# A change to a kernel

A Trainium2 kernel in Tile. Each change is traced through the code before it is run; then its result is given, and at the end why.

## The inputs

From the reference program:

~~~python
D_MODEL = 2048
BATCH = 1
SEQ = 256
DEPTH = 2
PLE_DIM = 256
D_FF = 4 * D_MODEL
N_EVEN = (DEPTH + 1) // 2
N_ODD = DEPTH // 2
NORM_EPS = 1e-6
POOL_WINDOWS = (2, 4, 8, 16)
POOL_GROUP = D_MODEL // 16
POOL_WIDTH = POOL_GROUP * len(POOL_WINDOWS)
GLA_HEADS = 4
GLA_WIDTH = D_MODEL - POOL_WIDTH
GLA_DV = GLA_WIDTH // GLA_HEADS
GLA_DK = GLA_DV // 2
GLA_QK = GLA_HEADS * GLA_DK
GLA_GATE_RANK = 16
GLA_TAU = 16.0
GLA_CHUNK = 64
EVEN_SPLITS = (POOL_WIDTH, POOL_WIDTH + GLA_QK, POOL_WIDTH + 2 * GLA_QK,
               POOL_WIDTH + 2 * GLA_QK + GLA_WIDTH, POOL_WIDTH + 2 * GLA_QK + 2 * GLA_WIDTH)
EVEN_IN = POOL_WIDTH + 2 * GLA_QK + 2 * GLA_WIDTH + GLA_GATE_RANK
EVEN_MIX = POOL_WIDTH + GLA_WIDTH
RWKV_HEAD = 64
RWKV_WIDTH = D_MODEL // 2
RWKV_HEADS = RWKV_WIDTH // RWKV_HEAD
RWKV_DECAY_RANK = 64
RWKV_A_RANK = 64
RWKV_GATE_RANK = 160
RWKV_IN = 3 * RWKV_WIDTH + RWKV_DECAY_RANK + RWKV_A_RANK + RWKV_GATE_RANK
RWKV_LN_EPS = 64e-5
DIL_HEAD = 128
~~~

The reference program's inputs, by name, type and shape:

~~~text
x: float32 [1, 256, 2048]
p: float32 [2, 1, 256, 256]
norm_mix_pre: float32 [2, 2048]
norm_mix_post: float32 [2, 2048]
norm_ffn_pre: float32 [2, 2048]
norm_ffn_post: float32 [2, 2048]
ev_w_in: float32 [1, 2048, 5136]
ev_w_out: float32 [1, 2048, 2048]
pool_w: float32 [1, 4, 128, 128]
pool_scale: float32 [1, 512]
gla_gate_w2: float32 [1, 16, 768]
gla_gate_b: float32 [1, 768]
gla_norm: float32 [1, 384]
od_w_in: float32 [1, 2048, 6432]
od_w_out: float32 [1, 2048, 2048]
rwkv_mu: float32 [1, 3360]
rwkv_w0: float32 [1, 1024]
rwkv_w2: float32 [1, 64, 1024]
rwkv_a0: float32 [1, 1024]
rwkv_a2: float32 [1, 64, 1024]
rwkv_g2: float32 [1, 160, 1024]
rwkv_k_k: float32 [1, 1024]
rwkv_k_a: float32 [1, 1024]
rwkv_r_k: float32 [1, 16, 64]
rwkv_ln_w: float32 [1, 1024]
rwkv_ln_b: float32 [1, 1024]
ffn_up: float32 [2, 2048, 8192]
ffn_down: float32 [2, 8192, 2048]
ple_proj: float32 [2, 256, 2048]
ple_gate: float32 [2, 2048, 2048]
ple_norm: float32 [2, 2048]
~~~

## The kernel

This version passes the check below. Parts that the changes do not touch are left out, as marked.

~~~python
import math
from contextlib import ExitStack
import numpy as np
import concourse.bass as bass
import concourse.tile as tile
from concourse import mybir
F32 = mybir.dt.float32
F32R = mybir.dt.float32r
U8 = mybir.dt.uint8
AF = mybir.ActivationFunctionType
ALU = mybir.AluOpType
# ... lines 12 to 17 stand in the diff
FF = 8192
EPS = 1e-6
LN_EPS = 64e-5
KAPPA = math.exp(-0.5)
WINDOWS = (2, 4, 8, 16)
DILS = ((128, 1), (512, 4), (2048, 16))
LEVELS = (64, 32, 16, 8, 4, 2, 1)
VECS = {}
NVEC = 0
for _name, _n in (("mix_pre", 32), ("ffn_pre", 32), ("ple", 32), ("pool_scale", 4), ("gate_b", 6),
                  ("mu_l", 3), ("mu_r", 8), ("mu_k", 8), ("mu_v", 8), ("w0", 8), ("a0", 8),
                  ("k_k", 8), ("k_a", 8), ("r_k", 8), ("ln_w", 8), ("ln_b", 8)):
# ... lines 30 to 33 left out
for _name, _n in (("ident", 128), ("band", 4 * 384), ("mask_g", 128), ("ones", 128), ("ones64", 128),
                  ("pick", 62), ("eye32", 1024), ("reset", 256), ("cos", 128), ("sin", 128), ("lnw", 384),
# ... lines 36 to 38 left out
def constants():
# ... lines 40 to 42 left out
    out["ident"] = np.eye(P, dtype=np.float32)
    band = np.zeros((P, 4, 384), np.float32)
    for g, w in enumerate(WINDOWS):
        full = np.zeros((S, S), np.float32)
        for tt in range(S):
# ... lines 48 to 59 left out
    out["eye32"] = np.broadcast_to(np.eye(32).reshape(1, -1), (P, 1024))
    out["ones"] = same.astype(np.float32)
    out["ones64"] = same.astype(np.float32) / 64
    out["reset"] = np.broadcast_to((t % 64 != 0).astype(np.float32), (P, S))
    inv = (10000.0 ** (-np.arange(64, dtype=np.float32) / np.float32(64))).astype(np.float32)
    ang = t.astype(np.float32)[:, None] * inv[None, :]
# ... lines 66 to 70 left out
        w += (dist >= 0) & (dist % dil == 0) & (dist <= win)
    lnw = np.where(w > 0, np.log(np.maximum(w, 1)), -1e30).astype(np.float32)
    out["lnw"] = np.concatenate([lnw[:128, :128], lnw[128:]], 1)
    gla = np.zeros((P, 8, P))
    for n, m in enumerate(LEVELS):
        blk = (i[:, None] // (2 * m)) == (i[None, :] // (2 * m))
        gla[:, n] = blk & (i[:, None] % (2 * m) < m) & (i[None, :] % (2 * m) >= m)
# ... lines 78 to 83 stand in the diff
        self.parts, self.taps = parts, taps or {}
        pool = lambda name, bufs, **kw: ctx.enter_context(tc.tile_pool(name=name, bufs=bufs, **kw))
        self.const = pool("const", 1)
        self.keep = pool("keep", 1)
        self.wr, self.wh, self.wl = pool("wr", 4), pool("wh", 3), pool("wl", 3)
        self.tp = pool("tp", 18)
        self.acc = pool("acc", ACB, space=PSUM)
        self.mp = pool("mp", MPB, space=PSUM)
        self.dl = pool("dl", DLB, space=PSUM)
        self.small = pool("small", 3)
        self.junk = pool("junk", 2)
        self.rbp = pool("rbp", 1)
        nc = self.nc
        self.vec = self.const.tile([P, NVEC], F32, name="vec")
        nc.sync.dma_start(out=self.vec, in_=a["vec"])
        self.ident = self.const.tile([P, P], F32, name="ident")
        nc.sync.dma_start(out=self.ident, in_=self.cst("ident"))
        self.one = self.const.tile([P, P], F32, name="one")
        nc.vector.memset(self.one, 1.0)
        self.eps = self.const.tile([P, 2], F32, name="eps")
        nc.vector.memset(self.eps[:, 0:1], EPS)
        nc.vector.memset(self.eps[:, 1:2], LN_EPS)
        self.x = [[self.keep.tile([P, 512], F32, name=f"x{tt}{c}") for c in range(4)] for tt in range(2)]
        self.ls = None
        self.load_x(0)
        self.pre = None
        if parts is None or parts[0] != "even":
            for c in range(1, 4):
                self.load_x(c)
    def load_x(self, c):
        for tt in range(2):
            self.nc.sync.dma_start(out=self.x[tt][c], in_=self.a["x"][tt * P:(tt + 1) * P, c * 512:(c + 1) * 512])
    def layer(self, i):
        if self.ls is not None:
# ... lines 118 to 120 left out
        lp = self.ls.enter_context(self.tc.tile_pool(name=f"ls{i}", bufs=1))
# ... lines 122 to 124 left out
        for k in range(2):
            ps = self.mp.tile([P, 512], F32, name="mp")
            for tt in range(2):
                nc.tensor.transpose(ps[:, tt * P:(tt + 1) * P], pin[:, tt, k * P:(k + 1) * P], self.ident)
            self.pT.append(self.newT())
# ... lines 130 to 132 left out
    def embed(self, i, upto):
        for c in range(self.pp_done, upto):
            self.bform(self.a["ple_proj"][i], self.pT, c * 512, 512,
                       lambda tt, ps: self.nc.scalar.copy(out=self.pp[tt][c], in_=ps))
# ... lines 137 to 140 left out
    def mask(self, out, name):
# ... lines 142 to 145 left out
    def v(self, name, i):
        o, n = VECS[name]
        assert i < n
        return self.vec[:, o + i:o + i + 1]
# ... lines 150 to 160 left out
        nc.scalar.copy(out=hi[:, :w], in_=raw[:, :w])
        nc.vector.tensor_tensor(out=lo[:, :w], in0=raw[:, :w], in1=hi[:, :w].bitcast(F32), op=ALU.subtract)
        return (hi[:, :w].rearrange("p (a n) -> p a n", n=n), lo[:, :w].rearrange("p (a n) -> p a n", n=n))
    def split(self, ps, hi, lo, scale=None):
# ... lines 165 to 174 left out
    def bform_g(self, w, xT, c0, n, sink, pre=()):
        nc = self.nc
        kts = len(xT)
        per = max(1, 1024 // n)
        ps = [self.acc.tile([P, 512], F32, name="acc") for _ in range(2)]
        k = 0
        while k < kts:
            a = min(per, kts - k)
            wh, wl = pre[k // per] if k // per < len(pre) else self.load_b(w, k, a, c0, n)
            for j in range(a):
                xh, xl = xT[k + j]
                first, last = k + j == 0, k + j == kts - 1
                for tt in range(2):
                    t = slice(tt * P, (tt + 1) * P)
                    nc.tensor.matmul(ps[tt][:, :n], xh[:, t], wh[:, j], start=first, stop=False)
                    nc.tensor.matmul(ps[tt][:, :n], xh[:, t], wl[:, j], start=False, stop=False)
                    nc.tensor.matmul(ps[tt][:, :n], xl[:, t], wh[:, j], start=False, stop=last)
                    if last:
                        sink(tt, ps[tt][:, :n])
                    yield 3 * n / 2400
            k += a
    def load_b(self, w, k, a, c0, n):
        return self.load(w[k * P:(k + a) * P, c0:c0 + n].rearrange("(a p) n -> p a n", p=P))
    def bform(self, *args, **kw):
        for _ in self.bform_g(*args, **kw):
            pass
    def aform_g(self, w, xT, c0, ps):
        nc = self.nc
        kts = len(xT)
        for k in range(0, kts, 8):
            wh, wl = self.load(w[k * P:(k + 8) * P, c0:c0 + P].rearrange("(a p) n -> p a n", p=P))
            for j in range(8):
                xh, xl = xT[k + j]
                nc.tensor.matmul(ps, wh[:, j], xh, start=k + j == 0, stop=False)
                nc.tensor.matmul(ps, wh[:, j], xl, start=False, stop=False)
                nc.tensor.matmul(ps, wl[:, j], xh, start=False, stop=k + j == kts - 1)
                yield 3 * S / 2400
    def aform(self, *args):
        for _ in self.aform_g(*args):
            pass
    def rstd(self, ssq, n, eps=0):
        nc = self.nc
        r = self.small.tile(list(ssq.shape), F32, name="rstd")
        nc.scalar.activation(out=r, in_=ssq, func=AF.Sqrt, bias=self.eps[:ssq.shape[0], eps:eps + 1], scale=1.0 / n)
        nc.vector.reciprocal(out=r, in_=r)
        return r
    def xT(self, gain):
# ... lines 222 to 224 left out
            ps = self.mp.tile([P, 512], F32, name="mp")
# ... lines 226 to 263 left out
    def ffn(self, i):
        nc, tc, a = self.nc, self.tc, self.a
        self.layer(i)
        xT = self.xT(lambda k: self.v("ffn_pre", i * KT + k))
        self.embed(i, 2)
        with ExitStack() as st:
# ... lines 270 to 292 left out
            def do_down(b, hT):
                for c in range(4):
                    def sink(tt, ps):
# ... lines 296 to 315 left out
    def ple(self, i):
        nc, tc, a = self.nc, self.tc, self.a
        self.layer(i)
        xT = self.xT(lambda k: self.v("ple", i * KT + k))
        self.embed(i, 4)
        with ExitStack() as st:
# ... lines 322 to 324 left out
            for c in range(4):
                def sink(tt, ps):
# ... lines 327 to 338 left out
        ps = self.mp.tile([P, 512], F32, name="mp")
        for tt in range(2):
# ... lines 341 to 344 left out
        nc.scalar.copy(out=rb, in_=ps[:, :S])
        return r, rb
    def even(self):
        nc, tc, a = self.nc, self.tc, self.a
        H, DK, DV = 4, 192, 384
# ... lines 350 to 354 left out
        xT = self.xT(lambda k: self.v("mix_pre", k))
        with ExitStack() as st:
            cp = st.enter_context(tc.tile_pool(name="ev_c", bufs=1))
# ... lines 358 to 384 left out
            ps = self.mp.tile([P, 512], F32, name="mp")
# ... lines 386 to 391 left out
                ps = self.mp.tile([P, 512], F32, name="mp")
# ... lines 393 to 406 left out
            qT, kT = big(), big()
# ... lines 408 to 428 left out
            def scores(left, right, jt, it):
                ps = self.mp.tile([P, 512], F32, name="mp")
                for h in range(H):
                    for e, (lh, j) in enumerate(left[h]):
                        nc.tensor.matmul(ps[:, h * P:(h + 1) * P], lh[:, jt * P:(jt + 1) * P],
                                         right[:, j * S + it * P:j * S + (it + 1) * P], start=e == 0, stop=e == 1)
                return ps.rearrange("p (h i) -> p h i", i=P)
            def level(m):
                t = big()
                bv = bsum.rearrange("p (a two m) -> p a two m", two=2, m=m)
                tv = t.rearrange("p (a two m) -> p a two m", two=2, m=m)
# ... lines 440 to 449 left out
            for n in range(8):
                lk, rq = (kT, qT) if n == 7 else (level(LEVELS[n]),) * 2
                lh = halves(lk, n)
# ... lines 453 to 463 left out
                ps = self.mp.tile([P, 512], F32, name="mp")
# ... lines 465 to 470 left out
                ps = self.mp.tile([P, 512], F32, name="mp")
# ... lines 472 to 475 left out
            for c in range(3):
                self.bform(w, xT, VV + 512 * c, 512,
                           lambda tt, ps: nc.scalar.mul(out=vv[tt][:, 512 * c:512 * (c + 1)], in_=ps,
                                                        mul=r[:, tt:tt + 1]))
# ... lines 480 to 482 left out
            for h in range(H):
                for tt in range(2):
                    ps = self.mp.tile([P, 512], F32, name="mp")
                    hs = slice(h * DV, (h + 1) * DV)
                    if tt == 0:
                        nc.tensor.matmul(ps[:, :DV], att[:, 0, h], vv[0][:, hs], start=True, stop=True)
                    else:
                        nc.tensor.matmul(ps[:, :DV], att[:, 2, h], vv[0][:, hs], start=True, stop=False)
                        nc.tensor.matmul(ps[:, :DV], att[:, 1, h], vv[1][:, hs], start=False, stop=True)
                    ssq = self.small.tile([P, 1], F32, name="ssq1")
                    nc.scalar.activation(out=oo[tt][:, hs], in_=ps[:, :DV], func=AF.Square, accum_out=ssq)
                    ro = self.rstd(ssq, DV)
                    nc.vector.scalar_tensor_tensor(out=oo[tt][:, hs], in0=ps[:, :DV], scalar=ro, in1=gn,
                                                   op0=ALU.mult, op1=ALU.mult)
            for tt in range(2):
                self.tap(f"oo{tt}", oo[tt])
            for h in range(H):
                hs = slice(h * DV, (h + 1) * DV)
                def sink(tt, ps):
                    sg = sp.tile([P, DV], F32, name="sg")
                    gate(sg, ps, tt)
                    nc.vector.tensor_tensor(out=oo[tt][:, hs], in0=oo[tt][:, hs], in1=sg, op=ALU.mult)
                if h < 3:
                    self.bform(w, xT, GO + h * DV, DV, sink)
                else:
                    for tt in range(2):
                        nc.vector.tensor_tensor(out=oo[tt][:, hs], in0=oo[tt][:, hs], in1=sg3[tt], op=ALU.mult)
                for j in range(3):
                    ps = self.mp.tile([P, 512], F32, name="mp")
                    cs = slice((3 * h + j) * P, (3 * h + j + 1) * P)
                    for tt in range(2):
                        nc.tensor.transpose(ps[:, tt * P:(tt + 1) * P], oo[tt][:, cs], self.ident)
# ... lines 515 to 517 left out
    def odd(self):
        nc, tc, a = self.nc, self.tc, self.a
        R0, K0, V0, L0, Q0 = 0, 1024, 2048, 3072, 3360
        w = a["od_w_in"]
        MU_R, MU_K, MU_V = 3, 11, 19
        xT = self.xT(lambda k: self.v("mix_pre", KT + k))
        rstd, rb = self.rows(self.x_ms())
        xs = nc.dram_tensor("x_spill", (8, P, 512), F32).ap()
        for tt in range(2):
            for c in range(4):
                nc.sync.dma_start(out=xs[4 * tt + c], in_=self.x[tt][c])
        co, dout = ([self.x[e][j // 2][:, (j % 2) * S:(j % 2 + 1) * S] for j in range(8)] for e in range(2))
        sc = nc.dram_tensor("rwkv_ops", (8, P, 5, S), F32).ap()
        ch = lambda t: t.rearrange("p (c t) -> p c t", t=64)
        mp = lambda: self.mp.tile([P, 512], F32, name="mp")
        H = [slice(64 * h, 64 * h + 64) for h in range(2)]
        mul = lambda o, x, y: nc.vector.tensor_tensor(out=o, in0=x, in1=y, op=ALU.mult)
        with ExitStack() as st:
            opened = lambda name, bufs, s=st: s.enter_context(tc.tile_pool(name=name, bufs=bufs))
            cp = opened("od_c", 1)
            zp = opened("od_z", 1)
# ... lines 539 to 542 left out
            mask = const(cp, "mask_g").rearrange("p (o t) -> p o t", o=2)
            ones, ones64 = const(cp, "ones"), const(cp, "ones64")
            L_all = cp.tile([P, 32, 64], F32, name="L_all")
            E_all = cp.tile([P, 32, 32], F32, name="E_all")
# ... lines 547 to 549 left out
            nc.vector.tensor_scalar(out=omu, in0=self.vec[:, m0:m0 + 27], scalar1=-1.0, scalar2=1.0,
                                    op0=ALU.mult, op1=ALU.add)
            o = VECS["k_a"][0]
            oka = cp.tile([P, 8], F32, name="oka")
            nc.vector.tensor_scalar(out=oka, in0=self.vec[:, o:o + 8], scalar1=-1.0, scalar2=1.0,
                                    op0=ALU.mult, op1=ALU.add)
            o = VECS["w0"][0]
            wa0 = cp.tile([P, 16], F32, name="wa0")
            nc.vector.tensor_scalar(out=wa0, in0=self.vec[:, o:o + 16], scalar1=0.5, scalar2=None, op0=ALU.mult)
            def shift(z, i, out):
                n = z.shape[0]
                nc.scalar.mul(out=out, in_=z, mul=omu[:n, i:i + 1])
                nc.vector.scalar_tensor_tensor(out=out[:, 1:], in0=z[:, :S - 1], scalar=self.vec[:n, m0 + i:m0 + i + 1],
# ... lines 563 to 575 stand in the diff
                pa = opened("od_a", 1, sa)
                p8 = opened("od_a8", 8, sa)
                p2 = opened("od_a2", 2, sa)
                reset = const(pa, "reset")
                pick = const(pa, "pick")
# ... lines 581 to 603 stand in the diff
                    nc.tensor.matmul(ps[:, S:512], w2a2[:, pc], la, start=True, stop=True)
                    cs = p2.tile([P, S], F32, name="cs")
                    sigmoid(cs, ps[:, :S], wa0[:, p:p + 1])
                    nc.vector.tensor_tensor_scan(out=cs, data0=reset, data1=cs, initial=0.0, op0=ALU.mult, op1=ALU.add)
                    nc.scalar.activation(out=e1s[p], in_=cs, func=AF.Exp, scale=-KAPPA)
# ... lines 609 to 633 stand in the diff
                                                   op0=ALU.mult, op1=ALU.mult)
                    nc.vector.scalar_tensor_tensor(out=ar[:, :, 0, 1:], in0=ch(kk)[:, :, 1:], scalar=-1.0,
                                                   in1=ch(e1)[:, :, :63], op0=ALU.mult, op1=ALU.mult)
                    nc.vector.tensor_scalar(out=ar[:, :, 0, 0], in0=ch(kk)[:, :, 0], scalar1=-1.0, scalar2=None,
                                            op0=ALU.mult)
                    mul(bv, kk, ra)
                    mul(bv, bv, e2)
                    nc.vector.tensor_scalar(out=ra, in0=ra, scalar1=self.v("k_a", p), scalar2=oka[:, p:p + 1],
# ... lines 642 to 662 stand in the diff
            nc.sync.dma_start(out=g2[:, 0], in_=a["rwkv_g2"][0:128, :])
# ... lines 664 to 692 stand in the diff
                Ab, Rb, Tb, Bb, Kb, Vb = BD[p % 2]
                e, m = EB[p % 2], MB[p % 2]
                ar = c2.tile([P, 4, 2, 64], F32, name="ar")
                nc.sync.dma_start(out=ar, in_=sc[p, :, 0:2].rearrange("p a b -> p (a b)")
                                  .rearrange("p (c o t) -> p c o t", o=2, t=64))
                four = lambda ap: ap.rearrange("p (c t) -> p c t", t=P)
                for h in H:
                    arv = sc[p, h, 0:2].rearrange("p a b -> p (a b)").rearrange("p (c o t) -> p c o t", o=2, t=64)
                    nc.sync.dma_start(out=Kb[h, :, h], in_=ch(sc[p, h, 4]))
                    nc.sync.dma_start(out=Bb[h, :, h], in_=ch(sc[p, h, 3]))
                    nc.sync.dma_start(out=Ab[h, :, h], in_=arv[:, :, 0])
# ... lines 704 to 745 stand in the diff
                    nc.tensor.matmul(px[:, :P], m[:, c, 0], T[:, 2, c], start=True, stop=state is None)
                    if state is not None:
# ... lines 748 to 766 stand in the diff
                            nc.vector.tensor_scalar(out=new, in0=pn, scalar1=dec, scalar2=None, op0=ALU.mult)
                        else:
                            nc.scalar.mul(out=state_d, in_=state, mul=dec)
# ... lines 770 to 787 stand in the diff
                nc.vector.tensor_tensor(out=y, in0=y, in1=t1, op=ALU.add)
# ... lines 789 to 794 stand in the diff
            for t in (cos, sin):
                for tt in range(2):
# ... lines 797 to 804 stand in the diff
                    o = d2.tile([P, 2, 2, 64], F32, name="ro")
                    t = d1.tile([P, 2, 2, 64], F32, name="rt")
                    mul(o[:, :, 0], pv[:, :, 0], cb)
                    mul(t[:, :, 0], pv[:, :, 1], sb)
                    mul(o[:, :, 1], pv[:, :, 1], cb)
# ... lines 810 to 858 stand in the diff
                self.split(co[p] if p < 8 else dout[p - 8], *mixT[p])
            for tt in range(2):
                for c in range(4):
                    nc.sync.dma_start(out=self.x[tt][c], in_=xs[4 * tt + c])
        self.out_proj(mixT, a["od_w_out"], 1)
    def out_proj(self, mixT, w, i):
        nc, tc = self.nc, self.tc
        self.layer(i)
        with tc.tile_pool(name=f"oy{i}", bufs=1) as yp:
            g = self.gains(yp, self.a["mix_post"][i:i + 1, :])
            y = [[yp.tile([P, 512], F32, name=f"y{tt}{c}") for c in range(4)] for tt in range(2)]
            part = self.small.tile([P, 2, 4], F32, name="ypart")
            for c in range(4):
                def sink(tt, ps):
                    self.note(part, tt, c, ps)
                    nc.vector.tensor_tensor(out=y[tt][c], in0=ps, in1=g[:, c * 512:(c + 1) * 512], op=ALU.mult)
                self.bform(w, mixT, c * 512, 512, sink)
            self.add_post(y, part)
    def run(self):
        parts = self.parts or ("even", "ffn0", "ple0", "odd", "ffn1", "ple1")
        for part in parts:
            if part[:-1] in ("ffn", "ple"):
                getattr(self, part[:-1])(int(part[-1]))
            else:
                getattr(self, part)()
            if "x_" + part in self.taps:
                for tt in range(2):
                    for c in range(4):
                        self.nc.sync.dma_start(out=self.taps["x_" + part][tt * P:(tt + 1) * P, c * 512:(c + 1) * 512],
                                               in_=self.x[tt][c])
_OUT = (1, S, D)
def arrays(inputs):
    g = {n: np.ascontiguousarray(np.asarray(v)) for n, v in inputs.items()}
    col = lambda v, n: np.ascontiguousarray(v.reshape(n, P).T)
# ... lines 893 to 905 left out
    for n in ("w0", "a0", "k_k", "k_a", "r_k", "ln_w", "ln_b"):
# ... lines 907 to 914 left out
def build(nc, arrs, parts=None, taps=()):
# ... lines 916 to 920 left out
    with tile.TileContext(nc) as tc:
        with ExitStack() as ctx:
            Trunk(ctx, tc, aps, out, parts, tp).run()
def kernel(**inputs):
    import concourse.bacc as bacc
    from concourse.bass_utils import run_bass_kernel_spmd
# ... lines 927 to 931 left out
~~~

## The check

Each version is built for the chip and then run in the instruction-level simulator with its race detector on. The run must end, and the outputs must be finite and agree with the reference within bounds. A version can fail by a data race, a semaphore race, a deadlock, NaN or inf, wrong values, a read of memory that it has not written, or a refusal by the build. The simulator fills memory that was never written with NaN and refuses most reads of bytes that still belong to an earlier tile. Tile gives a tile its slot at its first write; tiles of one tag take their slots in the order in which the code first writes them, while other ready work may be reordered; a deadlock over slots is found when the kernel is built. The race detector takes semaphore waits and drains, with what follows from them, as order. Queue order serves between TensorE's matmuls and transposes, except in the row-tile case below; on another engine it does not order a compute instruction's write after an earlier compute instruction's read, whatever the distance. It also counts as data races, when nothing orders them, two engines on one PSUM bank and 32-partition quadrant, reads included; two matmuls from different row tiles of one tiling mode into one bank and quadrant; and two Pool instructions in which different Q7 cores both read or both write the same 16 partitions, the cores being counted from each operand's start partition. A wait on an engine's compute instruction covers its earlier compute instructions. Most reads of SBUF or PSUM bytes last written under another tensor's name are refused, padding included.

## Change 1, to the kernel above

~~~diff
--- before.py
+++ after.py
@@ -12,6 +12,7 @@
 PSUM = bass.MemoryType.PSUM
 P = 128
 ACB, MPB, DLB = 3, 4, 1
+CW = 0.6
 S = 256
 D = 2048
 KT = D // P
@@ -78,6 +79,38 @@
     gla[:, 7] = np.eye(P)
     out["gla"] = gla
     return np.ascontiguousarray(np.concatenate([np.asarray(out[n], np.float32).reshape(P, -1) for n in CST], 1))
+class Drive:
+    def __init__(self):
+        self.t, self.chains, self.streams = 0.0, [], []
+    def chain(self, gen, wait=0.0, then=None):
+        self.chains.append([self.t + wait, gen, then])
+    def stream(self, gen, then=None):
+        self.streams.append((gen, then))
+    def run(self, until):
+        while not until():
+            for c in self.chains:
+                if c[0] <= self.t:
+                    break
+            else:
+                if not self.streams:
+                    self.t = min(c[0] for c in self.chains)
+                    continue
+                gen, then = self.streams[0]
+                try:
+                    self.t += next(gen)
+                except StopIteration:
+                    self.streams.pop(0)
+                    if then:
+                        then()
+                continue
+            try:
+                cost, wait = next(c[1])
+                self.t += cost
+                c[0] = self.t + wait
+            except StopIteration:
+                self.chains.remove(c)
+                if c[2]:
+                    c[2]()
 class Trunk:
     def __init__(self, ctx, tc, a, out, parts=None, taps=None):
         self.tc, self.nc, self.a, self.out = tc, tc.nc, a, out
@@ -563,13 +596,16 @@
                                                in1=out[:, 1:], op0=ALU.mult, op1=ALU.add)
             def project(c0, i, out):
                 ps = self.acc.tile([P, 512], F32, name="acc")
-                self.aform(w, xT, c0, ps[:, :S])
+                yield from self.aform_g(w, xT, c0, ps[:, :S])
                 z = zp.tile([P, S], F32, name="z")
                 mul(z, ps[:, :S], rb)
                 shift(z, i, out)
             def sigmoid(t, src, bias=0.0):
                 nc.scalar.activation(out=t, in_=src, func=AF.Tanh, scale=0.5, bias=bias)
                 nc.vector.tensor_scalar(out=t, in0=t, scalar1=0.5, scalar2=0.5, op0=ALU.mult, op1=ALU.add)
+            vs = dout
+            drive = Drive()
+            st.enter_context(tc.manual_schedule(engines={mybir.EngineType.PE}))
             lg, lh = (cp.tile([P, S], F32, name=n) for n in ("lg", "lh"))
             nc.gpsimd.memset(lh, 0.0)
             with ExitStack() as sa:
@@ -581,23 +617,30 @@
                 w2a2 = pa.tile([P, 1024], F32, name="w2a2")
                 nc.sync.dma_start(out=w2a2[0:64], in_=a["rwkv_w2"])
                 nc.sync.dma_start(out=w2a2[64:128], in_=a["rwkv_a2"])
+                p3 = opened("od_a3", 3, sa)
                 zl = pa.tile([P, 2, 288], F32, name="zl")
-                self.bform(w, xT, L0, 288, lambda tt, ps: nc.scalar.mul(out=zl[:, tt], in_=ps, mul=rstd[:, tt:tt + 1]))
                 lw, la, lz = (pa.tile([P, S], F32, name=n) for n in ("lw", "la", "lz"))
                 nc.gpsimd.memset(lw, 0.0)
                 nc.gpsimd.memset(la, 0.0)
-                for i, n in ((0, P), (1, P), (2, 32)):
-                    ps = mp()
-                    for tt in range(2):
-                        nc.tensor.transpose(ps[:n, tt * P:(tt + 1) * P], zl[:, tt, i * P:i * P + n], self.ident)
-                    shift(ps[:n, :S], i, (lz, lg, lh)[i][:n])
-                nc.scalar.activation(out=lw[0:64], in_=lz[0:64], func=AF.Tanh)
-                nc.vector.tensor_copy(out=la[64:128], in_=lz[64:128])
-                sigmoid(lg, lg)
-                sigmoid(lh[:32], lh[:32])
+                inv = pa.tile([P, S], F32, name="inv")
+                nc.gpsimd.memset(inv, 0.0)
+                bd = [pa.tile([P, 4, P], F32, name=f"bd{n}") for n in range(2)]
+                for t in bd:
+                    nc.gpsimd.memset(t, 0.0)
                 ks, e1s, e2s, rates = ([p8.tile([P, S], F32, name=n) for _ in range(8)] for n in ("k", "e1", "e2", "ra"))
-                pn = mp()
-                for p in range(8):
+                done = dict(low=False, norms=0, ops=0)
+                def low():
+                    for i, n in ((0, P), (1, P), (2, 32)):
+                        ps = mp()
+                        for tt in range(2):
+                            nc.tensor.transpose(ps[:n, tt * P:(tt + 1) * P], zl[:, tt, i * P:i * P + n], self.ident)
+                        shift(ps[:n, :S], i, (lz, lg, lh)[i][:n])
+                        yield 0.22, 0.0
+                    nc.scalar.activation(out=lw[0:64], in_=lz[0:64], func=AF.Tanh)
+                    nc.vector.tensor_copy(out=la[64:128], in_=lz[64:128])
+                    sigmoid(lg, lg)
+                    sigmoid(lh[:32], lh[:32])
+                def rate(p):
                     pc = slice(p * P, (p + 1) * P)
                     ps = mp()
                     nc.tensor.matmul(ps[:, 0:S], w2a2[:, pc], lw, start=True, stop=True)
@@ -609,25 +652,31 @@
                     nc.scalar.activation(out=e2s[p], in_=cs, func=AF.Exp, scale=KAPPA)
                     sigmoid(rates[p], ps[:, S:], wa0[:, 8 + p:9 + p])
                     nc.gpsimd.tensor_copy(out=decay[:, p], in_=ch(e1s[p])[:, :, 63])
-                    project(K0 + p * P, MU_K + p, ks[p])
+                    yield 0.87, 0.0
+                pn = mp()
+                def norm(p):
                     sq = p2.tile([P, S], F32, name="sq")
                     nc.scalar.activation(out=sq, in_=ks[p], func=AF.Square, scale=self.v("k_k", p))
+                    yield 0.0, 0.8
                     nc.tensor.matmul(pn[:32, :S], pick[:, 30 - 2 * p:62 - 2 * p], sq, start=p == 0, stop=p == 7)
-                inv = pa.tile([P, S], F32, name="inv")
-                nc.gpsimd.memset(inv, 0.0)
-                nc.scalar.activation(out=inv[:32], in_=pn[:32, :S], func=AF.Sqrt)
-                nc.vector.tensor_scalar(out=inv[:32], in0=inv[:32], scalar1=1e-12, scalar2=None, op0=ALU.max)
-                nc.vector.reciprocal(out=inv[:32], in_=inv[:32])
-                bd = [pa.tile([P, 4, P], F32, name=f"bd{n}") for n in range(2)]
-                for t in bd:
-                    nc.gpsimd.memset(t, 0.0)
-                for p in range(8):
-                    ps = mp()
+                    yield 0.43, 0.0
+                def normed():
+                    done["norms"] += 1
+                    if done["norms"] == 8:
+                        nc.scalar.activation(out=inv[:32], in_=pn[:32, :S], func=AF.Sqrt)
+                        nc.vector.tensor_scalar(out=inv[:32], in0=inv[:32], scalar1=1e-12, scalar2=None, op0=ALU.max)
+                        nc.vector.reciprocal(out=inv[:32], in_=inv[:32])
+                        for p in range(8):
+                            drive.chain(operands(p), 3.0 + 5 * p)
+                ops_ = [None] * 8
+                def operands(p):
                     sel = p2.tile([P, 2, 64], F32, name="sel")
                     nc.gpsimd.tensor_copy(out=sel, in_=self.ident[:, 2 * p:2 * p + 2, None].broadcast_to([P, 2, 64]))
+                    yield 0.0, 0.5
+                    ps = mp()
                     nc.tensor.matmul(ps[:, :S], sel.rearrange("p h d -> p (h d)"), inv, start=True, stop=True)
                     k, e1, e2, ra = ks[p], e1s[p], e2s[p], rates[p]
-                    op = p2.tile([P, 5, S], F32, name="op")
+                    op = ops_[p] = p3.tile([P, 5, S], F32, name="op")
                     ar = op[:, 0:2].rearrange("p a b -> p (a b)").rearrange("p (c o t) -> p c o t", o=2, t=64)
                     kk, bv, kb = op[:, 2], op[:, 3], op[:, 4]
                     nc.vector.scalar_tensor_tensor(out=kk, in0=k, scalar=self.v("k_k", p), in1=ps[:, :S],
@@ -642,21 +691,41 @@
                                             op0=ALU.mult, op1=ALU.add)
                     mul(k, k, ra)
                     mul(kb, k, e2)
-                    b = bd[p % 2]
                     for h in H:
-                        nc.scalar.copy(out=b[h, :, h], in_=ch(bv)[h])
-                    r = p2.tile([P, S], F32, name="r")
-                    project(R0 + p * P, MU_R + p, r)
-                    mul(ar[:, :, 1], ch(r), ch(e1))
-                    nc.vector.scalar_tensor_tensor(out=co[p], in0=r, scalar=self.v("r_k", p), in1=k,
+                        nc.scalar.copy(out=bd[p % 2][h, :, h], in_=ch(bv)[h])
+                    yield 0.43, 0.0
+                def inner(p, r):
+                    op = ops_[p]
+                    ar = op[:, 0:2].rearrange("p a b -> p (a b)").rearrange("p (c o t) -> p c o t", o=2, t=64)
+                    mul(ar[:, :, 1], ch(r), ch(e1s[p]))
+                    nc.vector.scalar_tensor_tensor(out=co[p], in0=r, scalar=self.v("r_k", p), in1=ks[p],
                                                    op0=ALU.mult, op1=ALU.mult)
+                    yield 0.0, 2.2
                     pg = mp().rearrange("p (c o t) -> p c o t", o=2, t=64)
                     for c in range(4):
-                        nc.tensor.matmul(pg[:, c], b[:, c], ar[:, c], start=True, stop=True)
+                        nc.tensor.matmul(pg[:, c], bd[p % 2][:, c], ar[:, c], start=True, stop=True)
                     nc.scalar.copy(out=L_all[:, 4 * p:4 * p + 4], in_=pg[:, :, 0])
-                    nc.vector.tensor_tensor(out=ch(kk), in0=pg[:, :, 1], in1=mask[:, 1:2].broadcast_to([P, 4, 64]),
+                    nc.vector.tensor_tensor(out=ch(op[:, 2]), in0=pg[:, :, 1], in1=mask[:, 1:2].broadcast_to([P, 4, 64]),
                                             op=ALU.mult)
                     nc.sync.dma_start(out=sc[p], in_=op)
+                    done["ops"] += 1
+                    yield 0.87, 0.0
+                def after_low():
+                    for p in range(8):
+                        drive.chain(rate(p), 3.0 + 5 * p)
+                drive.stream(self.bform_g(w, xT, L0, 288, lambda tt, ps: nc.scalar.mul(
+                    out=zl[:, tt], in_=ps, mul=rstd[:, tt:tt + 1])), lambda: drive.chain(low(), 1.0, after_low))
+                for p in range(8):
+                    drive.stream(project(K0 + p * P, MU_K + p, ks[p]), lambda p=p: drive.chain(norm(p), 1.2, normed))
+                def project_r(p):
+                    r = p2.tile([P, S], F32, name="r")
+                    yield from project(R0 + p * P, MU_R + p, r)
+                    drive.chain(inner(p, r), 0.8)
+                for p in range(8):
+                    drive.stream(project_r(p))
+                for p in range(8):
+                    drive.stream(project(V0 + p * P, MU_V + p, vs[p]))
+                drive.run(lambda: done["ops"] == 8 and not drive.chains)
             c1, c2, c3 = opened("od_1", 1), opened("od_2", 2), opened("od_3", 3)
             g2 = c1.tile([P, 2, 1024], F32, name="g2")
             nc.gpsimd.memset(g2[:, 1], 0.0)
@@ -664,29 +733,32 @@
             nc.sync.dma_start(out=g2[0:32, 1], in_=a["rwkv_g2"][128:160, :])
             BD = [[c1.tile([P, 4, P], F32, name=f"{m}bd{n}") for m in "ARTBKV"] for n in range(2)]
             EB = [c1.tile([P, 4, P], F32, name=f"EB{n}") for n in range(2)]
-            LB = c1.tile([P, 4, P], F32, name="LB")
+            LB, DB = (c1.tile([P, 4, P], F32, name=n) for n in ("LB", "DB"))
             MB = [c1.tile([P, 4, 2, P], F32, name=f"MB{n}") for n in range(2)]
-            for t in BD[0] + BD[1] + EB + [LB] + MB:
+            for t in BD[0] + BD[1] + EB + [LB, DB] + MB:
                 nc.gpsimd.memset(t, 0.0)
-            vs = dout
             sb = tc.tile_pool(name="od_sub", bufs=1)
             pb = sb.__enter__()
             G, Dn = (pb.tile([P, 32, 32], F32, name=n) for n in ("G", "Dn"))
             nc.sync.dma_start(out=Dn, in_=self.cst("eye32").rearrange("p (t s) -> p t s", s=32))
-            for q in range(4):
-                qs, b = slice(32 * q, 32 * q + 32), 32 * (q % 2)
-                nc.vector.transpose(out=G[qs], in_=L_all[qs, :, b:b + 32].rearrange("s u t -> s t u"))
-            def eliminate(s):
-                tmp = pb.tile([P, 256], F32, name="tmp")
-                n, m = 31 - s, s + 1
-                tv = tmp[:, :n * m].rearrange("p (t j) -> p t j", j=m)
-                mul(tv, G[:, m:, s:s + 1].broadcast_to([P, n, m]), Dn[:, s:s + 1, :m].broadcast_to([P, n, m]))
-                nc.vector.tensor_tensor(out=Dn[:, m:, :m], in0=Dn[:, m:, :m], in1=tv, op=ALU.add)
-            for p in range(8):
-                for s in range(4 * p, min(4 * p + 4, 31)):
-                    eliminate(s)
-                project(V0 + p * P, MU_V + p, vs[p])
-            nc.vector.transpose(out=E_all.rearrange("p u t -> p t u"), in_=Dn)
+            def invert():
+                for q in range(4):
+                    qs, b = slice(32 * q, 32 * q + 32), 32 * (q % 2)
+                    nc.vector.transpose(out=G[qs], in_=L_all[qs, :, b:b + 32].rearrange("s u t -> s t u"))
+                    yield 0.0, 2.0
+                for s in range(31):
+                    tmp = pb.tile([P, 256], F32, name="tmp")
+                    n, m = 31 - s, s + 1
+                    tv = tmp[:, :n * m].rearrange("p (t j) -> p t j", j=m)
+                    mul(tv, G[:, m:, s:s + 1].broadcast_to([P, n, m]), Dn[:, s:s + 1, :m].broadcast_to([P, n, m]))
+                    nc.vector.tensor_tensor(out=Dn[:, m:, :m], in0=Dn[:, m:, :m], in1=tv, op=ALU.add)
+                    yield 0.0, 0.3 + 0.0035 * n * m
+                nc.vector.transpose(out=E_all.rearrange("p u t -> p t u"), in_=Dn)
+                nc.vector.transpose(out=L_all[:, :, 0:32].rearrange("p u s -> p s u"),
+                                    in_=Dn.rearrange("p t s -> p s t"))
+                yield 0.0, 2.0
+            drive.chain(invert(), 1.5)
+            drive.run(lambda: not drive.chains)
             sb.__exit__(None, None, None)
             def pair(p):
                 pc, us = slice(p * P, (p + 1) * P), slice(4 * p, 4 * p + 4)
@@ -704,42 +776,42 @@
                     nc.sync.dma_start(out=Rb[h, :, h], in_=arv[:, :, 1])
                     nc.sync.dma_start(out=Tb[h, :, h], in_=ch(sc[p, h, 2]))
                     nc.scalar.copy(out=Vb[h, :, h], in_=ch(vs[p])[h])
+                for q in range(4):
+                    qs = slice(32 * q, 32 * q + 32)
+                    nc.scalar.copy(out=e[qs, :, qs], in_=E_all[qs, us])
+                for h in range(2):
+                    q0, q1 = slice(64 * h, 64 * h + 32), slice(64 * h + 32, 64 * h + 64)
+                    nc.scalar.copy(out=LB[q0, :, q1], in_=L_all[q0, us, 32:64])
+                    nc.vector.tensor_copy(out=DB[q0, :, q0], in_=L_all[q0, us, 0:32])
+                yield 0.0, 2.0
+                ps = four(mp())
+                for c in range(4):
+                    nc.tensor.matmul(ps[:, c], LB[:, c], DB[:, c], start=True, stop=True)
+                cd = c1.tile([P, 4, P], F32, name="cd")
+                nc.scalar.copy(out=cd, in_=ps)
+                yield 0.87, 0.9
+                ps = four(mp())
+                for c in range(4):
+                    nc.tensor.matmul(ps[:, c], cd[:, c], e[:, c], start=True, stop=True)
+                for h in range(2):
+                    q0, q1 = slice(64 * h, 64 * h + 32), slice(64 * h + 32, 64 * h + 64)
+                    nc.vector.tensor_copy(out=e[q0, :, q1], in_=ps[q0, :, q1])
+                yield 0.87, 0.5
+                T = c2.tile([P, 3, 4, P], F32, name="T")
+                for n, t in ((2, Vb), (1, Kb), (0, Bb)):
+                    ps = four(mp())
+                    for c in range(4):
+                        nc.tensor.transpose(ps[:, c], t[:, c], self.ident)
+                    nc.scalar.copy(out=T[:, n], in_=ps)
+                    yield 0.44, 0.3
                 pg = mp().rearrange("p (c o t) -> p c o t", o=2, t=64)
                 for c in range(4):
                     nc.tensor.matmul(pg[:, c], Kb[:, c], ar[:, c], start=True, stop=True)
                 for h in H:
                     nc.vector.tensor_tensor(out=m[h, :, :, h], in0=pg[h],
                                             in1=mask[h, None].broadcast_to([64, 4, 2, 64]), op=ALU.mult)
-                T = c2.tile([P, 3, 4, P], F32, name="T")
-                for n, t in enumerate((Bb, Kb, Vb)):
-                    ps = four(mp())
-                    for c in range(4):
-                        nc.tensor.transpose(ps[:, c], t[:, c], self.ident)
-                    nc.scalar.copy(out=T[:, n], in_=ps)
-                for q in range(4):
-                    qs = slice(32 * q, 32 * q + 32)
-                    nc.scalar.copy(out=e[qs, :, qs], in_=E_all[qs, us])
-                for h in range(2):
-                    q0, q1 = slice(64 * h, 64 * h + 32), slice(64 * h + 32, 64 * h + 64)
-                    nc.gpsimd.memset(e[q0, :, q1], 0.0)
-                    nc.scalar.copy(out=LB[q0, :, q1], in_=L_all[q0, us, 32:64])
-                ps = four(mp())
-                for c in range(4):
-                    nc.tensor.transpose(ps[:, c], e[:, c], self.ident)
-                dm, cd = (c1.tile([P, 4, P], F32, name=n) for n in ("dm", "cd"))
-                nc.scalar.copy(out=dm, in_=ps)
-                ps = four(mp())
-                for c in range(4):
-                    nc.tensor.matmul(ps[:, c], LB[:, c], dm[:, c], start=True, stop=True)
-                nc.scalar.copy(out=cd, in_=ps)
-                ps = four(mp())
-                for c in range(4):
-                    nc.tensor.matmul(ps[:, c], cd[:, c], e[:, c], start=True, stop=True)
-                for h in range(2):
-                    q0, q1 = slice(64 * h, 64 * h + 32), slice(64 * h + 32, 64 * h + 64)
-                    nc.vector.tensor_copy(out=e[q0, :, q1], in_=ps[q0, :, q1])
+                yield 0.87, 1.2
                 y = c2.tile([P, S], F32, name="y")
-                py = mp()
                 state = None
                 for c in range(4):
                     px = mp()
@@ -748,19 +820,16 @@
                         nc.tensor.matmul(px[:, :P], Ab[:, c], state, start=False, stop=True)
                     xx = c2.tile([P, P], F32, name="xx")
                     nc.vector.tensor_copy(out=xx, in_=px[:, :P])
+                    yield 0.22 if c == 0 else 0.44, CW
                     nc.tensor.matmul(px[:, P:S], e[:, c], xx, start=True, stop=True)
                     uu = c2.tile([P, P], F32, name="uu")
                     nc.vector.tensor_copy(out=uu, in_=px[:, P:S])
+                    yield 0.22, CW
+                    old = state
                     if c < 3:
                         pn = px[:, S:S + P]
                         nc.tensor.matmul(pn, T[:, 1, c], T[:, 2, c], start=True, stop=False)
                         nc.tensor.matmul(pn, T[:, 0, c], uu, start=False, stop=True)
-                    yc = py[:, c * P:(c + 1) * P]
-                    nc.tensor.matmul(yc, uu, Tb[:, c], start=True, stop=False)
-                    if state is not None:
-                        nc.tensor.matmul(yc, state, Rb[:, c], start=False, stop=False)
-                    nc.tensor.matmul(yc, T[:, 2, c], m[:, c, 1], start=False, stop=True)
-                    if c < 3:
                         new = c3.tile([P, P], F32, name="st")
                         dec = decay[:, p, c:c + 1]
                         if state is None:
@@ -770,18 +839,28 @@
                             nc.vector.scalar_tensor_tensor(out=new, in0=pn, scalar=dec, in1=state_d,
                                                            op0=ALU.mult, op1=ALU.add)
                         state, state_d = new, c2.tile([P, P], F32, name="sd")
-                for h in H:
-                    nc.scalar.copy(out=ch(y[h]), in_=four(py[h])[:, :, h])
+                        yield 0.44, CW
+                    yc = px[:, 384:]
+                    nc.tensor.matmul(yc, uu, Tb[:, c], start=True, stop=False)
+                    if old is not None:
+                        nc.tensor.matmul(yc, old, Rb[:, c], start=False, stop=False)
+                    nc.tensor.matmul(yc, T[:, 2, c], m[:, c, 1], start=False, stop=True)
+                    for h in H:
+                        nc.scalar.copy(out=y[h, 64 * c:64 * c + 64], in_=yc[h, h])
+                    yield 0.65 if c else 0.44, 0.0 if c < 3 else 0.9
                 ps = mp()
                 nc.tensor.matmul(ps[:, :S], ones64, y, start=True, stop=True)
                 nc.vector.tensor_tensor(out=y, in0=y, in1=ps[:, :S], op=ALU.subtract)
                 t1 = c2.tile([P, S], F32, name="t1")
                 nc.scalar.activation(out=t1, in_=y, func=AF.Square)
-                nc.tensor.matmul(ps[:, S:], ones64, t1, start=True, stop=True)
-                nc.scalar.activation(out=t1, in_=ps[:, S:], func=AF.Sqrt, bias=self.eps[:, 1:2])
+                yield 0.44, 1.2
+                pv = mp()
+                nc.tensor.matmul(pv[:, :S], ones64, t1, start=True, stop=True)
+                nc.scalar.activation(out=t1, in_=pv[:, :S], func=AF.Sqrt, bias=self.eps[:, 1:2])
                 nc.vector.reciprocal(out=t1, in_=t1)
                 mul(y, y, t1)
                 nc.scalar.activation(out=y, in_=y, func=AF.Identity, scale=self.v("ln_w", p), bias=self.v("ln_b", p))
+                yield 0.44, 0.5
                 ps = mp()
                 nc.tensor.matmul(ps[:, :S], ones, co[p], start=True, stop=True)
                 mul(t1, ps[:, :S], vs[p])
@@ -789,6 +868,7 @@
                 for n in range(2):
                     nc.tensor.matmul(ps[:, S:], g2[:, n, pc], (lg, lh)[n], start=n == 0, stop=n == 1)
                 mul(co[p], y, ps[:, S:])
+                yield 1.31, 0.0
             d1, d2 = opened("od_d", 1), opened("od_e", 2)
             cos, sin = const(d1, "cos"), const(d1, "sin")
             lnw = const(d1, "lnw")
@@ -797,8 +877,8 @@
                     nc.vector.tensor_scalar(out=t[:, tt * 64:tt * 64 + 64], in0=t[:, tt * 64:tt * 64 + 64],
                                             scalar1=rstd[:, tt:tt + 1], scalar2=None, op0=ALU.mult)
             ac = lambda: self.dl.tile([P, 512], F32, name="dl")
-            def rope(c0, scale, dst):
-                ps2 = self.dl.tile([P, 512], F32, name="dl").rearrange("p (h t) -> p h t", t=S)
+            def rope(c0, dst, n, scale, then=None):
+                ro = []
                 def sink(tt, ps):
                     pv = ps.rearrange("p (h two i) -> p h two i", h=2, two=2)
                     cb, sb = (t[:, None, tt * 64:tt * 64 + 64].broadcast_to([P, 2, 64]) for t in (cos, sin))
@@ -810,49 +890,76 @@
                     mul(t[:, :, 1], pv[:, :, 0], sb)
                     nc.vector.tensor_tensor(out=o[:, :, 0], in0=o[:, :, 0], in1=t[:, :, 0], op=ALU.subtract)
                     nc.vector.tensor_tensor(out=o[:, :, 1], in0=o[:, :, 1], in1=t[:, :, 1], op=ALU.add)
-                    for e in range(2):
-                        nc.tensor.transpose(ps2[:, e, tt * P:(tt + 1) * P], o[:, e].rearrange("p two i -> p (two i)"),
-                                            self.ident)
-                self.bform(w, xT, c0, S, sink)
-                nc.scalar.mul(out=dst, in_=ps2, mul=scale)
+                    ro.append(o)
+                def turn():
+                    ps2 = ac().rearrange("p (h t) -> p h t", t=S)
+                    for tt in range(2):
+                        for e in range(2):
+                            nc.tensor.transpose(ps2[:, e, tt * P:(tt + 1) * P],
+                                                ro[tt][:, e].rearrange("p two i -> p (two i)"), self.ident)
+                    dst[n] = d1.tile([P, 2, S], F32, name=n + "T")
+                    nc.scalar.mul(out=dst[n], in_=ps2, mul=scale)
+                    yield 0.44, 0.0
+                drive.stream(self.bform_g(w, xT, c0, S, sink), lambda: drive.chain(turn(), 2.0, then))
+            def weigh(h, t):
+                qT, kT = t["q"], t["k"]
+                ps = ac()
+                nc.tensor.matmul(ps[:, 0:P], qT[:, h, 0:P], kT[:, h, 0:P], start=True, stop=True)
+                nc.tensor.matmul(ps[:, P:384], qT[:, h, P:S], kT[:, h], start=True, stop=True)
+                pr = t["p"][h] = d2.tile([P, 384], F32, name="pr")
+                nc.vector.tensor_tensor(out=pr, in0=ps[:, :384], in1=lnw, op=ALU.add)
+                mx = self.small.tile([P, 4], F32, name="mx")
+                parts = (slice(0, P), slice(P, 384))
+                for n, sl in enumerate(parts):
+                    nc.vector.tensor_reduce(out=mx[:, n:n + 1], in_=pr[:, sl], axis=mybir.AxisListType.X,
+                                            op=ALU.max, negate=True)
+                    nc.scalar.activation(out=pr[:, sl], in_=pr[:, sl], func=AF.Exp, bias=mx[:, n:n + 1],
+                                         accum_out=mx[:, 2 + n:3 + n])
+                nc.vector.reciprocal(out=mx[:, 2:4], in_=mx[:, 2:4])
+                for n, sl in enumerate(parts):
+                    nc.vector.tensor_scalar(out=pr[:, sl], in0=pr[:, sl], scalar1=mx[:, 2 + n:3 + n], scalar2=None,
+                                            op0=ALU.mult)
+                yield 0.65, 4.0
+                ps = ac()
+                for n in range(3):
+                    nc.tensor.transpose(ps[:, n * P:(n + 1) * P], pr[:, n * P:(n + 1) * P], self.ident)
+                nc.scalar.copy(out=pr, in_=ps[:, :384])
+                yield 0.33, 0.0
             def dilated(j):
-                qT, kT, vt = (d1.tile([P, 2, S], F32, name=n) for n in ("qT", "kT", "vt"))
-                self.bform(w, xT, Q0 + 2048 + j * S, S,
-                           lambda tt, ps: nc.scalar.mul(out=vt[:, tt], in_=ps, mul=rstd[:, tt:tt + 1]))
-                rope(Q0 + 1024 + j * S, 1.0, kT)
-                rope(Q0 + j * S, P ** -0.5, qT)
-                for h in range(2):
-                    ps = ac()
-                    nc.tensor.matmul(ps[:, 0:P], qT[:, h, 0:P], kT[:, h, 0:P], start=True, stop=True)
-                    nc.tensor.matmul(ps[:, P:384], qT[:, h, P:S], kT[:, h], start=True, stop=True)
-                    pr = d2.tile([P, 384], F32, name="pr")
-                    nc.vector.tensor_tensor(out=pr, in0=ps[:, :384], in1=lnw, op=ALU.add)
-                    mx = self.small.tile([P, 4], F32, name="mx")
-                    parts = (slice(0, P), slice(P, 384))
-                    for n, sl in enumerate(parts):
-                        nc.vector.tensor_reduce(out=mx[:, n:n + 1], in_=pr[:, sl], axis=mybir.AxisListType.X,
-                                                op=ALU.max, negate=True)
-                        nc.scalar.activation(out=pr[:, sl], in_=pr[:, sl], func=AF.Exp, bias=mx[:, n:n + 1],
-                                             accum_out=mx[:, 2 + n:3 + n])
-                    nc.vector.reciprocal(out=mx[:, 2:4], in_=mx[:, 2:4])
-                    for n, sl in enumerate(parts):
-                        nc.vector.tensor_scalar(out=pr[:, sl], in0=pr[:, sl], scalar1=mx[:, 2 + n:3 + n], scalar2=None,
-                                                op0=ALU.mult)
-                    ps = ac()
-                    for n in range(3):
-                        nc.tensor.transpose(ps[:, n * P:(n + 1) * P], pr[:, n * P:(n + 1) * P], self.ident)
-                    pt = d1.tile([P, 384], F32, name="pt")
-                    nc.scalar.copy(out=pt, in_=ps[:, :384])
-                    hs = slice(h * P, (h + 1) * P)
-                    ps = ac()
-                    nc.tensor.matmul(ps[:, 0:P], vt[:, 0, hs], pt[:, 0:P], start=True, stop=True)
-                    nc.tensor.matmul(ps[:, P:S], vt[:, 0, hs], pt[:, P:S], start=True, stop=False)
-                    nc.tensor.matmul(ps[:, P:S], vt[:, 1, hs], pt[:, S:384], start=False, stop=True)
-                    nc.scalar.copy(out=dout[2 * j + h], in_=ps[:, :S])
-            for p in range(8):
-                pair(p)
+                t = {"p": [None, None], "n": 0}
+                def values():
+                    vt = t["v"] = d1.tile([P, 2, S], F32, name="vt")
+                    yield from self.bform_g(w, xT, Q0 + 2048 + j * S, S, lambda tt, ps: nc.scalar.mul(
+                        out=vt[:, tt], in_=ps, mul=rstd[:, tt:tt + 1]))
+                def attend():
+                    for h in range(2):
+                        hs, vt, pt = slice(h * P, (h + 1) * P), t["v"], t["p"][h]
+                        ps = ac()
+                        nc.tensor.matmul(ps[:, 0:P], vt[:, 0, hs], pt[:, 0:P], start=True, stop=True)
+                        nc.tensor.matmul(ps[:, P:S], vt[:, 0, hs], pt[:, P:S], start=True, stop=False)
+                        nc.tensor.matmul(ps[:, P:S], vt[:, 1, hs], pt[:, S:384], start=False, stop=True)
+                        nc.scalar.copy(out=dout[2 * j + h], in_=ps[:, :S])
+                        yield 0.65, 0.8
+                def ready():
+                    t["n"] += 1
+                    if t["n"] == 3:
+                        drive.chain(attend(), 1.0)
+                def scores():
+                    for h in range(2):
+                        drive.chain(weigh(h, t), 0.8 + h, ready)
+                rope(Q0 + 1024 + j * S, t, "k", 1.0)
+                rope(Q0 + j * S, t, "q", P ** -0.5, scores)
+                drive.stream(values(), ready)
+            left = [0]
+            def paired(p):
+                left[0] += 1
+                if p + 2 < 8:
+                    drive.chain(pair(p + 2), 6.0, lambda: paired(p + 2))
+            for p in range(2):
+                drive.chain(pair(p), 6.0 + 5 * p, lambda p=p: paired(p))
             for j in range(4):
                 dilated(j)
+            drive.run(lambda: left[0] == 8 and not drive.chains and not drive.streams)
             mixT = []
             for p in range(16):
                 mixT.append(self.newT())
~~~

### Trace

1. Hunks in order.
- `CW = 0.6`: a wait constant.
- `Drive`: an emission scheduler with a virtual clock `t`. Ready chains go first, in list order; otherwise the first stream takes one step.
- `project` becomes a generator over `aform_g` (tags `acc`, `z`). `vs = dout` moves up, and PE gets a manual schedule.
- First phase: pool `od_a3` (3 slots, tag `op`). `low`, `rate`, `norm`, `operands` and `inner` become chains; the K, R and V projections become streams. `bd` keeps two buffers, chosen by `p % 2`; `pn` holds one `mp` slot.
- `DB` is new, and `invert` becomes a chain. `L_all[:, :, 0:32]` is overwritten with a transpose of `Dn`.
- `pair`: `dm` and the `e` memset go, the T order changes, and `py` becomes `px[:, 384:]`.
- `rope`, `weigh`, `attend` and `values` become chains and streams interleaved with the pairs.

2. `norm`: does `start=p == 0` come first, and is `stop=p == 7` last? K streams end more than 5.12 apart, and `norm` needs 1.2 and then 0.8 of clock, so the order is 0..7. `pn` takes its slot at norm(0). The other `mp` tiles of this phase are written and consumed within one segment, so four slots suffice.

3. Do the rates precede `operands`? A step of `aform_g` costs 3*256/2400 = 0.32, and 16 steps make 5.12. The 288-wide stream takes 32*0.36 = 11.52. `low` runs at 12.80 and ends at 13.46, so rate(7) is ready at 13.46+3+35 = 51.46. K7 ends at 11.52+40.96+0.66+6.96+3.01 = 63.11. All rates are emitted by then, so `e1s`, `e2s` and `rates` have writers.

4. When does `normed` start the operands? After K7 ends, norm(7) runs at 4 steps (1.28), is ready again at 2.08, and runs at 7 steps (2.24) with cost 0.43. Call that moment 0. R0 has 9 steps left. operands(p) is ready at 3+5p, and its second part comes at least 0.5 later.

5. Does operands(0) precede inner(0)? R0 ends at 2.88, so inner(0) is ready at 3.68. operands(0) makes `sel` at 3.20 and is ready at 3.70. The grid goes 3.52, 3.84. At 3.84 both are ready and operands(0) is earlier in the list, so it goes first. Then at 4.27 inner(0) writes `ar[:, :, 1]`. Good order.

6. `bd` has two buffers. operands(p) writes `bd[p % 2][h, :, h]` in its second part (call it O). inner(p) reads `bd[p % 2][:, c]` only after `yield 0.0, 2.2` (call it I). Is I(p) always emitted before O(p+2)? `operands` runs on a period of 5, while each of R1 to R5 takes at least 5.12 plus 0.43 plus 0.87 = 6.42, so `inner` drifts late. By hand:
- I(0) 6.51, O(1) 8.66, R1 ends 9.73.
- inner(1) starts 10.69, I(1) 12.93; O(2) 14.44, after I(0). R2 ends 16.15.
- inner(2) starts 17.11; O(3) 18.71, after I(1); I(2) 19.46. R3 ends 22.57.
- inner(3) starts 23.53, O(4) 23.85, after I(2); I(3) 25.88; O(5) 28.67, after I(3). R4 ends 29.42.
- inner(4) starts 30.38, ready 32.58, I(4) 32.62; operands(6) is ready at 33.0 and O(6) is 34.13, after I(4). R5 ends 35.84.

7. The next trip, p = 5. R5's end checks by sum: 2.88 + 5*5.12 + 7*0.43 + 5*0.87 = 35.84. inner(5) is ready at 36.64 and starts on the grid at 36.80; its second part is ready at 39.00. operands(7) is ready at 38.0, runs at 38.08, is ready again at 38.58 and runs at 38.72. So O(7) = 38.72 is emitted before I(5), which cannot come before 39.00. Both use `bd[1]`.

8. What follows? `nc.scalar.copy(out=bd[p % 2][h, :, h], in_=ch(bv)[h])` for p=7 is earlier in program order than inner(5)'s `nc.tensor.matmul(pg[:, c], bd[p % 2][:, c], ar[:, c], ...)`. Tile keeps the traced order: the matmul waits for the copy and reads pair 7's B. No race arises, since a dependency stands between them. The bytes are written under the same name, so no read is refused. `L_all[:, 20:24]` and the masked `op[:, 2]` of pair 5 then combine pair 7's `bv` with pair 5's `ar`. Both feed pair 5's heads: `invert` and `LB`/`DB` through `L_all`, and `Tb` through `sc[5]`. The clock is plain Python, so this order is fixed at build.

9. Is the result finite? The mix pairs pair 5's `e1` with pair 7's `e2`, so the decays no longer cancel exactly. Entries can grow, but nothing divides by zero, and fp32 overflow would need extreme exponents. Wrong finite numbers are likelier than inf.

10. `op` has three slots. op(7) takes op(4)'s slot; I(4) and its DMA were emitted at 32.62, before O(7). That closes.

11. V streams: after R7, about 3 of clock passes before `ops` reaches 8, then `invert` gives about 40; V needs 41. vs[0] is long done before pair(0), and any remainder is ahead of the dilated streams.

12. Does `attend` overwrite `vs` through `dout[2 * j + h]` too early? A pair takes about 27 plus contention: pair 0 and pair 1 end near 40 and 45 after their start. attend(0) needs 30.72 of stream time plus all chain costs, near 80. Later j lag further behind. No clobber.

13. Removed memset of `e[q0, :, q1]`: the `cd` product contracts over q1 rows only, and `e[q1]` is untouched there. `DB[q0, :, q0]` holds the transposed inverse that `dm` held. `px[:, 384:]` is a disjoint 128 columns of the bank, its group starting after the earlier ones in it closed. These hold.

14. `st` has three slots with two pairs in flight: a write may wait for the other pair's `yc` matmul, which does not depend on that write. `dl` with one slot is consumed within each segment. No cycle is visible.

15. Weighing: the finding of step 7 is deterministic and hits two heads' scores for pair 5; nothing found earlier stops the build or the run. The forecast is finite output that misses the reference, with NaN from mismatched decays a lesser possibility.

Verdict before the run: it gives wrong values (chance of passing: 7 in 100).

### Result

The version produced NaN or inf.

~~~text
NonfiniteError: tmp_13350 has 12 nonfinite elements, 0.04528985507246377%
~~~

## Trying a fix

Step 7's swapped `bd[1]` contents reach `invert`: 12 / 0.0004528985507 = 26,496 = 128 * 207 elements, the `tmp` of `s = 8` or `s = 22` (23 * 9). Mismatched decays compound into overflow. `operands(p+2)` must follow `inner(p)`; chaining it there needs no extra buffer.

~~~diff
--- before.py
+++ after.py
@@ -667,5 +667,5 @@
                         nc.vector.tensor_scalar(out=inv[:32], in0=inv[:32], scalar1=1e-12, scalar2=None, op0=ALU.max)
                         nc.vector.reciprocal(out=inv[:32], in_=inv[:32])
-                        for p in range(8):
+                        for p in range(2):
                             drive.chain(operands(p), 3.0 + 5 * p)
                 ops_ = [None] * 8
@@ -721,5 +721,5 @@
                     r = p2.tile([P, S], F32, name="r")
                     yield from project(R0 + p * P, MU_R + p, r)
-                    drive.chain(inner(p, r), 0.8)
+                    drive.chain(inner(p, r), 0.8, lambda: p + 2 < 8 and drive.chain(operands(p + 2), 3.0))
                 for p in range(8):
                     drive.stream(project_r(p))
~~~

`operands(p + 2)` is now created only after `inner(p)` has emitted its reads, so each `bd` buffer keeps its pair's data. It becomes ready 3.0 + 0.5 later, while `inner(p + 2)` needs the rest of one R stream and a whole further one, over 6, so `ops_` is set in time. No space is added. The remaining risk is a hidden fault in the interleaved pairs, where `LB`, `DB` and `cd` are single. Chance of passing: 77 in 100.

The patched version passed the check.

The pass bears out the order fault of step 7: with `operands(p + 2)` created when `inner(p)` ends, no non-finite value appears and the outputs agree with the reference; the patched version was not run on a chip. The overflow path stays inferred. The patch cures the fault and gives up the fixed starting times of six `operands` chains. That `operands(p)` precedes `inner(p)` still rests on the clock, as does the use of single `LB`, `DB` and `cd` by two pairs.

## Why change 1 failed

The deciding rule comes from the code: emission order fixes which pair's B a matmul reads. A dependency drawn from that order removes the race, not the wrong operand, so a chip would compute from the same wrong B (not run). Before the change one iteration of `p` wrote its buffer and read it before the next iteration began. Two buffers then sufficed at any pace.

The trace in hindsight. Steps 6 to 8 found the cause. Step 9 went wrong, and step 15 rested on it: "nothing divides by zero, and fp32 overflow would need extreme exponents" was written without bounding the exponents or following `L_all` through the elimination.

The printed code gives both. `reset` restarts the scan every 64 positions, and `scale=KAPPA` bounds `e2` near exp(0.6065 × 64), about 7e16. `invert` then repeatedly forms `mul(tv, G[...], Dn[...])` and adds the result back into `Dn`, so a few such factors in one product can pass 3.4e38. Step 8 had already noted that pair 5's part of `L_all` feeds `invert`, but stopped there.

The bound makes overflow possible, not certain, and no run shows the values. It should still have moved the forecast towards NaN or inf.

To carry over. When chains on a virtual clock share a buffer by `p % 2`, every write for `p + 2` must be emitted after the last read for `p`. Either follow both chains on the clock, with starting times and costs included, or create the writer when the reader ends, as the patch does. If mismatched scale factors then enter a recurrence, bound their product before choosing between wrong values and inf.
